# Low-half split for the dense units moved from GpSimd to VectorE, with VectorE's main and tail schedules unrolled and the expert-row gathers reissued in order over three buffers

A Trainium2 kernel in raw Bass, reviewed for correctness before it was run.

## The reference

~~~python
import math
import jax, jax.numpy as jnp
from jax import lax
import numpy as np
D_MODEL = 2048
BATCH = 1
SEQ = 512
DEPTH = 1
CHUNK = 64
Q_BLOCK = 128
HEAD_DIM = 128
N_FOX_HEADS = 8
N_SB_HEADS = 8
D_FOX = N_FOX_HEADS * HEAD_DIM
D_SB = N_SB_HEADS * HEAD_DIM
D_MIX = D_FOX + D_SB
D_IN = 4 * D_FOX + 3 * D_SB + N_FOX_HEADS
N_KEYS = 128
N_EXPERTS = N_KEYS * N_KEYS
PEER_HEADS = 8
PEER_TOPK = 16
PEER_DKEY = 256
PEER_HALF = PEER_DKEY // 2
PEER_TOK_BLOCK = 128
EPS = 1e-6
kernel_name = "fox_stickbreak_peer_hybrid_block"
def rmsnorm(x, g):
    xf = x.astype(jnp.float32)
    r = lax.rsqrt(jnp.mean(xf * xf, axis=-1, keepdims=True) + EPS)
    return (xf * r).astype(x.dtype) * g
def fox_block(q_blk, k_ctx, v_ctx, c_q, c_k, t0):
    logits = jnp.einsum('bhqd,bhkd->bhqk', q_blk, k_ctx,
                        preferred_element_type=jnp.float32) * (HEAD_DIM ** -0.5)
    logits = logits + c_q[..., :, None] - c_k[..., None, :]
    tq = t0 + jnp.arange(q_blk.shape[2])
    tk = jnp.arange(k_ctx.shape[2])
    mask = tk[None, :] <= tq[:, None]
    logits = jnp.where(mask, logits, -jnp.inf)
    p = jax.nn.softmax(logits, axis=-1)
    return jnp.einsum('bhqk,bhkd->bhqd', p.astype(v_ctx.dtype), v_ctx)
def stick_breaking_block(q_blk, k_ctx, v_ctx, t0):
    z = jnp.einsum('bhqd,bhkd->bhqk', q_blk, k_ctx,
                   preferred_element_type=jnp.float32) * (HEAD_DIM ** -0.5)
    tq = t0 + jnp.arange(q_blk.shape[2])
    tk = jnp.arange(k_ctx.shape[2])
    mask = tk[None, :] < tq[:, None]
    log_beta = jax.nn.log_sigmoid(z)
    log_1mb = jnp.where(mask, jax.nn.log_sigmoid(-z), 0.0)
    suffix = lax.cumsum(log_1mb, axis=3, reverse=True) - log_1mb
    a = jnp.where(mask, jnp.exp(log_beta + suffix), 0.0)
    return jnp.einsum('bhqk,bhkd->bhqd', a.astype(v_ctx.dtype), v_ctx)
def hybrid_mixer(xn, w_in, b_forget, q_norm_g, k_norm_g, w_out):
    B, S, _ = xn.shape
    proj = xn @ w_in
    def heads(t, n_heads):
        return t.reshape(B, S, n_heads, HEAD_DIM).transpose(0, 2, 1, 3)
    o = 0
    q_f = rmsnorm(heads(proj[..., o:o + D_FOX], N_FOX_HEADS), q_norm_g); o += D_FOX
    k_f = rmsnorm(heads(proj[..., o:o + D_FOX], N_FOX_HEADS), k_norm_g); o += D_FOX
    v_f = heads(proj[..., o:o + D_FOX], N_FOX_HEADS); o += D_FOX
    gate_f = jax.nn.sigmoid(proj[..., o:o + D_FOX]); o += D_FOX
    q_s = heads(proj[..., o:o + D_SB], N_SB_HEADS); o += D_SB
    k_s = heads(proj[..., o:o + D_SB], N_SB_HEADS); o += D_SB
    v_s = heads(proj[..., o:o + D_SB], N_SB_HEADS); o += D_SB
    f_logit = proj[..., o:o + N_FOX_HEADS].astype(jnp.float32) + b_forget
    log_f = jax.nn.log_sigmoid(f_logit)
    c = jnp.cumsum(log_f, axis=1).transpose(0, 2, 1)
    fox_out, sb_out = [], []
    for i in range(S // Q_BLOCK):
        t0 = i * Q_BLOCK
        end = t0 + Q_BLOCK
        fox_out.append(fox_block(q_f[:, :, t0:end], k_f[:, :, :end], v_f[:, :, :end],
                                 c[:, :, t0:end], c[:, :, :end], t0))
        sb_out.append(stick_breaking_block(q_s[:, :, t0:end], k_s[:, :, :end],
                                           v_s[:, :, :end], t0))
    fox = jnp.concatenate(fox_out, axis=2).transpose(0, 2, 1, 3).reshape(B, S, D_FOX)
    sb = jnp.concatenate(sb_out, axis=2).transpose(0, 2, 1, 3).reshape(B, S, D_SB)
    mixed = jnp.concatenate([fox * gate_f, sb], axis=-1)
    return mixed @ w_out
def peer_ffn(xn, w_pq, sub_keys, u, v):
    B, S, D = xn.shape
    T = B * S
    xt = xn.reshape(T, D)
    q = (xt @ w_pq).reshape(T, PEER_HEADS, 2, PEER_HALF)
    s = jnp.einsum('thcd,hcnd->thcn', q, sub_keys,
                   preferred_element_type=jnp.float32)
    s1, i1 = lax.top_k(s[:, :, 0], PEER_TOPK)
    s2, i2 = lax.top_k(s[:, :, 1], PEER_TOPK)
    cand = (s1[..., :, None] + s2[..., None, :]).reshape(T, PEER_HEADS, PEER_TOPK * PEER_TOPK)
    cidx = (i1[..., :, None] * N_KEYS + i2[..., None, :]).reshape(T, PEER_HEADS, PEER_TOPK * PEER_TOPK)
    top_s, pos = lax.top_k(cand, PEER_TOPK)
    idx = jnp.take_along_axis(cidx, pos, axis=-1)
    g = jax.nn.softmax(top_s, axis=-1).astype(xn.dtype)
    n_blk = T // PEER_TOK_BLOCK
    E = PEER_HEADS * PEER_TOPK
    def block(args):
        xb, ib, gb = args
        ub = u[ib]
        h = jax.nn.gelu(jnp.einsum('ted,td->te', ub, xb), approximate=False)
        vb = v[ib]
        return jnp.einsum('te,ted->td', gb * h, vb)
    out = lax.map(block, (xt.reshape(n_blk, PEER_TOK_BLOCK, D),
                          idx.reshape(n_blk, PEER_TOK_BLOCK, E),
                          g.reshape(n_blk, PEER_TOK_BLOCK, E)))
    return out.reshape(B, S, D)
def setup_inputs(seed: int = 0) -> dict:
    key = jax.random.key(seed)
    ks = jax.random.split(key, 14)
    f32 = jnp.float32
    nrm = lambda k, shape, scale: jax.random.normal(k, shape, f32) * scale
    return {
        "x": jax.random.normal(ks[0], (BATCH, SEQ, D_MODEL), f32),
        "attn_norm_g": 1.0 + nrm(ks[1], (DEPTH, D_MODEL), 0.02),
        "w_in": nrm(ks[2], (DEPTH, D_MODEL, D_IN), D_MODEL ** -0.5),
        "b_forget": 3.0 + nrm(ks[3], (DEPTH, N_FOX_HEADS), 0.5),
        "q_norm_g": 1.0 + nrm(ks[4], (DEPTH, HEAD_DIM), 0.02),
        "k_norm_g": 1.0 + nrm(ks[5], (DEPTH, HEAD_DIM), 0.02),
        "w_out": nrm(ks[6], (DEPTH, D_MIX, D_MODEL), D_MIX ** -0.5),
        "ffn_norm_g": 1.0 + nrm(ks[7], (DEPTH, D_MODEL), 0.02),
        "w_peer_q": nrm(ks[8], (DEPTH, D_MODEL, PEER_HEADS * PEER_DKEY), D_MODEL ** -0.5),
        "peer_sub_keys": nrm(ks[9], (DEPTH, PEER_HEADS, 2, N_KEYS, PEER_HALF), PEER_HALF ** -0.5),
        "peer_u": nrm(ks[10], (DEPTH, N_EXPERTS, D_MODEL), D_MODEL ** -0.5),
        "peer_v": nrm(ks[11], (DEPTH, N_EXPERTS, D_MODEL), PEER_HEADS ** -0.5),
    }
def reference(x, attn_norm_g, w_in, b_forget, q_norm_g, k_norm_g, w_out,
              ffn_norm_g, w_peer_q, peer_sub_keys, peer_u, peer_v):
    h = x
    for l in range(DEPTH):
        xn = rmsnorm(h, attn_norm_g[l])
        h = h + hybrid_mixer(xn, w_in[l], b_forget[l], q_norm_g[l], k_norm_g[l], w_out[l])
        hn = rmsnorm(h, ffn_norm_g[l])
        h = h + peer_ffn(hn, w_peer_q[l], peer_sub_keys[l], peer_u[l], peer_v[l])
    return h
_drawn_inputs = setup_inputs
def setup_inputs(seed=0):
    import zlib
    import numpy as np
    out = dict(_drawn_inputs(seed))
    spreads = {}
    factors = {'q_norm_g': 7.606, 'k_norm_g': 6.608}
    for name, (base, spread) in spreads.items():
        noise = np.random.default_rng([zlib.crc32(name.encode()), seed]).standard_normal(out[name].shape)
        drawn = base * np.exp(spread * noise) if base else spread * noise
        out[name] = __import__('jax').numpy.asarray(drawn.astype(out[name].dtype))
    for name, factor in factors.items():
        out[name] = (out[name] * factor).astype(out[name].dtype)
    return out
~~~

## The kernel before

This version passed the check below.

Parts that the change does not touch are left out, as marked.

~~~python
from contextlib import ExitStack
import concourse.bass as bass
from concourse import mybir
F32 = mybir.dt.float32
F32R = mybir.dt.float32r
BF16 = mybir.dt.bfloat16
U32 = mybir.dt.uint32
ALU = mybir.AluOpType
ACT = mybir.ActivationFunctionType
AX = mybir.AxisListType
P = 128
T = 512
D = 2048
TB = T // P
KC = D // P
HD = 128
NFOX = 8
NSB = 8
HEADS = NFOX + NSB
PH = 8
TOPK = 16
NKEYS = 128
GRP = 4
NGRP = NKEYS // GRP
CH = D // 512
LAG = 9
DB = TB - 1
TD = DB * P
NMAIN = NGRP - LAG
GT = 32
NGC = TD // GT
SLOTS = PH * TOPK
TILES0, TILES = 6, 10
GM = 5
GTAIL = (2, 1)
G_TAIL0 = GM * NMAIN
EPS = 1e-6
SCALE = float(HD) ** -0.5
LOWEST = -3.0e38
MASKED = -1.0e30
N_FOX = 1
N_SB = N_FOX + 4 * NFOX
N_OUT = N_SB + 3 * NSB
N_PQ = N_OUT + CH * (HEADS // 4)
N_PRO = N_PQ + 2 * PH
N_MAIN = N_PRO + GRP * LAG
N_TAIL = N_MAIN + 2 * GRP * NMAIN
N_END = N_TAIL + GRP * LAG
assert TILES0 + DB * TILES == GRP * LAG
assert G_TAIL0 + (LAG // 2) * sum(GTAIL) + 1 == SLOTS
M_PQ = N_OUT
M_PRO = M_PQ + 2 * PH
M_MAIN = M_PRO + GRP * LAG
MAIN_BUF = (0, 1, 2, 0, 1, 2, 0, 1, 2, 1)
TAIL_BUF = (0, 1, 2, 0, 1, 2)
MAIN_BACK = (4, 2, 4, 3, 3, 3, 3, 3, 3, 2)
TAIL_BACK = (3, 2, 3, 3, 3, 3)
TICKETS = 4
TOPK_STEPS = 21
FOX_OFF = [P * i * (i + 1) // 2 for i in range(TB + 1)]
COL_OFF = [0]
for _j in range(TB):
    COL_OFF.append(COL_OFF[-1] + P * (TB - _j))
TRI = FOX_OFF[TB]
def build(nc, x, attn_g, w_in, b_forget, q_g, k_g, w_out, ffn_g, ffn_row, w_pq, sub_keys, u, v, u_rows,
          v_rows, out):
    ctx = ExitStack()
    with ctx:
        def sb(name, shape, dt=F32):
            return ctx.enter_context(nc.sbuf_tensor(name, shape, dt))
        def sem(name):
            return ctx.enter_context(nc.semaphore(name))
        score_dram = nc.dram_tensor("score_scratch", [TB, P, 2 * PH * NKEYS], F32, kind="Internal").ap()
        gate_dram = nc.dram_tensor("gate_scratch", [NGC, P, NKEYS * GT], F32, kind="Internal").ap()
        act_dram = nc.dram_tensor("act_scratch", [NKEYS, P, TD], F32, kind="Internal").ap()
# ... lines 76 to 145 left out
        banks = [ctx.enter_context(nc.psum_tensor(f"bank{b}", [P, 512], F32)) for b in range(8)]
        gemm_bank = [banks[4], banks[5]]
        CHUNK_BANKS = [[banks[6], banks[7], banks[4], banks[5]], banks[0:4]]
        GATE_BANKS = [banks[6], banks[7], banks[3], banks[1]]
        DENSE_BANKS = [[banks[6], banks[7], banks[3]], banks[0:3]]
# ... lines 151 to 231 left out
        def load(sp, k, src, i=0, stride=0):
# ... lines 233 to 235 left out
            else:
                sp.wait_ge(lo_done, k - 1 + stride * i)
            sp.dma_start(raw[s][:], src).then_inc(raw_loaded[s], 16)
        def split_hi(act, k, i=0, stride=0):
            s = k % 2
            act.wait_ge(raw_loaded[s], 16 * (k // 2 + 1) + 8 * stride * i)
            if not (isinstance(i, int) and k + stride * i < 2):
                act.wait_ge(unit_done, k - 1 + stride * i)
            nc.scalar.activation(wh[s][:], raw[s][:], ACT.Copy).then_inc(hi_done, 1)
        def split_lo(pool, k, i=0, stride=0):
            s = k % 2
            pool.wait_ge(hi_done, k + 1 + stride * i)
            nc.gpsimd.tensor_tensor(wl[s][:], raw[s][:], wh[s][:].bitcast(F32),
                                    ALU.subtract).then_inc(lo_done, 1)
        def gemm(pe, k, m, i=0, stride=0, mstride=0, width=T, between=None):
            s, b = k % 2, m % 2
            w_h = wh[s][:].rearrange("p (c e) -> p c e", e=P)
            w_l = wl[s][:].rearrange("p (c e) -> p c e", e=P)
            pe.wait_ge(lo_done, k + 1 + stride * i)
            if not (isinstance(i, int) and m + mstride * i < 2):
                pe.wait_ge(freed[b], m // 2 + (mstride // 2) * i)
            dst = gemm_bank[b][:, 0:width]
            for c in range(KC):
# ... lines 259 to 262 left out
                if c == KC - 1:
                    last.then_inc(unit_done, 1)
                if between is not None and c % 2 == 1:
                    between(c // 2)
        def chunk_unit(pe, k, set_, first, final, a_hi, a_lo, prev, i=0, stride=0):
            s = k % 2
            w_h = wh[s][:].rearrange("p (e n) -> p e n", e=GRP)
            w_l = wl[s][:].rearrange("p (e n) -> p e n", e=GRP)
            pe.wait_ge(lo_done, k + 1 + stride * i)
            for e in range(GRP):
                for tb, bank in enumerate(set_):
# ... lines 274 to 283 left out
            mm.then_inc(unit_done, 1)
        def add_chunk(dve, k, done, c, set_, i=0, stride=0, dstride=0):
            for tb, bank in enumerate(set_):
                if tb < len(set_) - 1:
# ... lines 288 to 320 left out
        def norm_dve(dve, z):
# ... lines 322 to 340 left out
            def rest(n):
                g, a, tb = 16 * z + n, n % 4, n // 4
                dve.wait_ge(xh_done, g + 1)
                nc.vector.tensor_tensor(
                    xl[:, 4 * a:4 * a + 4, tb * P:(tb + 1) * P],
                    scaled[g % 2].rearrange("p (c t) -> p c t", c=4),
                    xh[:, 4 * a:4 * a + 4, tb * P:(tb + 1) * P].bitcast(F32),
                    ALU.subtract).then_inc(xl_done, 1)
            scale_rows(0)
            scale_rows(1)
# ... lines 351 to 360 left out
                for a in range(4):
                    g = 16 * z + 4 * tb + a
                    if tb >= 2:
                        pe.wait_ge(gained, g - 7)
                    bank = banks[(4 * tb + a) % 8]
                    for j in range(4):
                        c = 4 * a + j
                        mm = nc.tensor.transpose(bank[:, j * P:(j + 1) * P],
                                                 rows[tb % 2][:, c * P:(c + 1) * P], ident[:])
                    mm.then_inc(turned, 1)
        def zero(n):
            return isinstance(n, int) and n <= 0
        def in_main(j, g=0, ahead=0):
            b = MAIN_BUF[j]
            per = MAIN_BUF.count(b)
            return (g * len(MAIN_BUF) + (len(MAIN_BUF) * ahead + j), b,
                    g * per + (per * ahead + MAIN_BUF[:j].count(b) + 1), MAIN_BACK[j])
        def in_tail(j, i=0, ahead=0):
            b = TAIL_BUF[j]
            per = TAIL_BUF.count(b)
            return (i * len(TAIL_BUF) + (2 * G_TAIL0 + len(TAIL_BUF) * ahead + j), b,
                    i * per + (MAIN_BUF.count(b) * NMAIN + per * ahead + TAIL_BUF[:j].count(b) + 1), TAIL_BACK[j])
        def wait_from(eng, s, n):
            if not zero(n):
                eng.wait_ge(s, n)
        def evacuated(eng, m, i=0, ms=0):
            eng.wait_ge(freed[m % 2], m // 2 + 1 + (ms // 2) * i)
        def fox_at(buf, i):
            return buf[:, FOX_OFF[i]:FOX_OFF[i + 1]]
        def col_at(buf, j):
            return buf[:, COL_OFF[j]:COL_OFF[j + 1]]
        def mixed_at(h):
            if isinstance(h, int):
                return mixed[:, h * T:(h + 1) * T]
            return mixed[:, bass.ds(h * T, T)]
        @block.sync
        def _(sp):
# ... lines 398 to 423 left out
            sp.dma_start(keysT, sub_keys).then_inc(keys_loaded, 16)
            def store_scores(j0, i=0):
                j = j0 + 2 * i
                sp.wait_ge(score_out, j + 1)
                sp.dma_start(score_dram_j[j], s_out[j0 % 2].rearrange("p (b n) -> p b n", b=TB)
                             ).then_inc(score_stored[j0 % 2], 16)
            load(sp, N_PQ + 2, w_pq[2])
            with sp.Fori(0, 6) as i:
# ... lines 432 to 437 left out
            store_scores(13)
            load(sp, N_PRO + 1, u[1])
            store_scores(14)
            store_scores(15)
            def store_h(et, m, slot, i=0, ms=0):
                evacuated(sp, m, i, ms)
                sp.dma_start(act_dram[et], h_out[slot]).then_inc(h_stored[slot], 16)
            for s in range(2):
                sp.wait_ge(score_stored[s], 16 * PH)
            sp.sem_inc(gate_stored, 16)
            for s in range(2):
                sp.sem_inc(h_stored[s], 16)
            sp.sem_inc(gather_used, TICKETS)
            sp.wait_ge(xtok_done, 1)
            sp.dma_start(s_cur, score_dram[TB - 1]).then_inc(cur_loaded, 16)
            for k in range(TILES0):
                load(sp, N_PRO + k + 2, u[k + 2])
                if k:
                    store_h(k - 1, M_PRO + k - 1, (k - 1) % 2)
            sp.wait_ge(topk_step, TOPK_STEPS)
            sp.dma_start(s_cur, score_dram[0]).then_inc(cur_loaded, 16)
            with sp.Fori(0, DB) as t:
                for j in range(TILES):
                    k = TILES0 + j
                    load(sp, N_PRO + k + 2, u[t * TILES + (k + 2)], t, TILES)
# ... lines 463 to 466 left out
                    if j >= TILES - 4:
                        q = j - (TILES - 4)
                        sp.wait_ge(gate_out, t * 32 + (8 * q + 8 + len(GATE_BANKS)))
                        sp.dma_start(gate_dram[t * 4 + q], gate_piece).then_inc(gate_stored, 16)
            k = TILES0 + DB * TILES - 1
# ... lines 472 to 484 left out
            load_group(0)
            def main_sp(g, last):
                for k in range(8):
                    kk = k + 2
# ... lines 489 to 502 left out
                    if k == 5:
                        load_gates(g + 1)
            with sp.Fori(0, NMAIN - 1) as g:
                main_sp(g, False)
            main_sp(NMAIN - 1, True)
            def tail_sp(i, r):
                sp.wait_ge(w_lo, i * 8 + 4 * (NMAIN + r + 1))
                load_group(i * 2 + (NMAIN + 1 + r))
                for c in range(CH):
                    load(sp, N_TAIL + 4 * r + c + 2, v[i * 8 + (4 * NMAIN + 4 * r + c + 2)], i, 8)
            with sp.Fori(0, LAG // 2) as i:
                tail_sp(i, 0)
                tail_sp(i, 1)
            for n in range(2, CH):
                load(sp, N_END - CH + n, v[CH * NGRP - CH + n])
            out_t = out.rearrange("(b p) d -> p b d", p=P)
            for c in range(CH):
                sp.wait_ge(chunk_out, 24 + 3 * (4 * (NGRP - 1) + c + 1))
                sp.dma_start(out_t[:, 0:DB, c * 512:(c + 1) * 512],
                             acc[:, 0:DB, c * 512:(c + 1) * 512]).then_inc(y_stored, 16)
            sp.wait_ge(gather_used, TICKETS + 2 * SLOTS)
            sp.dma_start(out_t[:, DB, :], acc[:, DB, :]).then_inc(y_stored, 16)
            sp.wait_ge(y_stored, 16 * (CH + 1))
        @block.gpsimd
        def _(pool):
            nc.gpsimd.memset(ones[:], 1.0)
            nc.gpsimd.memset(neg_ones, -1.0)
            nc.gpsimd.memset(ident[:], 0.0)
            nc.gpsimd.memset(fox_mask, 0.0)
            nc.gpsimd.memset(eps[:], EPS)
            nc.gpsimd.memset(cl, 0.0)
            nc.gpsimd.memset(cr, 0.0).then_inc(const_base, 1)
            pool.wait_ge(const_base, 1)
            nc.gpsimd.memset(cl[32:40], -1.0)
            nc.gpsimd.memset(cr[0:PH], 1.0).then_inc(const_base, 1)
            pool.wait_ge(const_base, 2)
            nc.gpsimd.iota(iota128[:], [[1, P]], base=0, channel_multiplier=0,
                           allow_small_or_imprecise_dtypes=True)
            nc.gpsimd.iota(iota16[:], [[1, TOPK]], base=0, channel_multiplier=0,
                           allow_small_or_imprecise_dtypes=True)
            nc.gpsimd.affine_select(out=neg_tri, in_=neg_ones, compare_op=ALU.is_ge, fill=0.0,
                                    base=0, pattern=[[-1, P]], channel_multiplier=1)
            nc.gpsimd.affine_select(out=strict, in_=ones[:], compare_op=ALU.is_gt, fill=0.0,
                                    base=0, pattern=[[1, P]], channel_multiplier=-1)
            nc.gpsimd.affine_select(out=sb_mask, in_=fox_mask, compare_op=ALU.is_gt, fill=MASKED,
                                    base=0, pattern=[[1, P]], channel_multiplier=-1)
            nc.gpsimd.affine_select(out=ident[:], in_=ident[:], compare_op=ALU.not_equal, fill=1.0,
                                    base=0, pattern=[[-1, P]], channel_multiplier=1).then_inc(const_base, 1)
            pool.wait_ge(const_base, 3)
            nc.gpsimd.affine_select(out=fox_mask, in_=fox_mask, compare_op=ALU.is_ge, fill=MASKED,
                                    base=0, pattern=[[-1, P]], channel_multiplier=1)
            nc.gpsimd.tensor_copy(ident_b, ident[:]).then_inc(const_ready, 1)
            with pool.Fori(0, N_PRO // 2) as i:
                split_lo(pool, 0, i, 2)
                split_lo(pool, 1, i, 2)
            split_lo(pool, N_PRO - 1)
            split_lo(pool, N_PRO)
            with pool.Fori(0, (N_MAIN - N_PRO) // 2) as i:
                split_lo(pool, N_PRO + 1, i, 2)
                split_lo(pool, N_PRO + 2, i, 2)
            def gather(table, slot, place):
                q, b, _, back = place
                pool.wait_ge(gather_used, q + (TICKETS + 1 - back))
                nc.gpsimd.indirect_dma_start(
                    out=rows_g[b], out_offset=None, in_=table,
                    in_offset=bass.IndirectOffsetOnAxis(ap=g_idx[:, slot:slot + 1], axis=0)
                ).then_inc(gathered[b], 16)
            def group_gathers(s0, ns, place):
                def issue(j):
                    gather(u_rows if j < ns else v_rows, s0 + j % ns, place(j))
                return issue
            pool.wait_ge(gate_stored, 16 * NGC + 16)
            pool.wait_ge(chosen_done, 1)
            first = group_gathers(0, GM, in_main)
            first(0)
            def main_pool(g, nxt):
                mine = group_gathers(GM * g, GM, lambda j: in_main(j, g))
                for k in range(8):
                    split_lo(pool, N_MAIN + k + 1, g, 8)
                    for j in ((1, 2), (3,), (4,), (5, 6), (7,), (8,), (9,), ())[k]:
                        mine(j)
                nxt(0)
            for g in range(NMAIN - 1):
                main_pool(g, group_gathers(GM * (g + 1), GM, lambda j, g=g: in_main(j, g, 1)))
            main_pool(NMAIN - 1, group_gathers(G_TAIL0, GTAIL[0], in_tail))
            def tail_pool(i, nxt):
                even = group_gathers(G_TAIL0 + 3 * i, GTAIL[0], lambda j: in_tail(j, i))
                odd = group_gathers(G_TAIL0 + 3 * i + GTAIL[0], GTAIL[1], lambda j: in_tail(4 + j, i))
                for c in range(CH):
                    split_lo(pool, N_TAIL + c + 1, i, 8)
                    if c < CH - 1:
                        even(c + 1)
                odd(0)
                split_lo(pool, N_TAIL + CH + 1, i, 8)
                odd(1)
                for c in range(1, CH):
                    split_lo(pool, N_TAIL + CH + c + 1, i, 8)
                nxt(0)
            for i in range(LAG // 2 - 1):
                tail_pool(i, group_gathers(G_TAIL0 + 3 * (i + 1), GTAIL[0], lambda j, i=i: in_tail(j, i, 1)))
            final = group_gathers(SLOTS - 1, 1, lambda j: in_tail(j, LAG // 2))
            tail_pool(LAG // 2 - 1, final)
            split_lo(pool, N_END - 3)
            final(1)
            split_lo(pool, N_END - 2)
            split_lo(pool, N_END - 1)
        @block.scalar
        def _(act):
            act.wait_ge(const_ready, 1)
            act.wait_ge(x_loaded, 16 * TB)
            norm_act(act, 0)
            def forget_act():
                evacuated(act, 0)
                nc.scalar.activation(ftmp, flog, ACT.Abs).then_inc(act_step, 1)
                act.wait_ge(act_step, 1)
                nc.scalar.activation(ftmp, ftmp, ACT.Exp, scale=-1.0).then_inc(act_step, 1)
                act.wait_ge(act_step, 2)
                nc.scalar.activation(ftmp, ftmp, ACT.Ln, bias=ones[0:PH, 0:1]).then_inc(act_step, 1)
# ... lines 621 to 717 left out
            def query_out(k, m, i=0):
                act.wait_ge(unit_done, k + 1 + 2 * i)
                nc.scalar.activation(qp[(m - M_PQ) % 2], gemm_bank[m % 2][:],
                                     ACT.Copy).then_inc(freed[m % 2], 1)
            def query_slot(j, i, first):
                if not first:
                    act.wait_ge(score_done, 2 * i + j - 1)
# ... lines 725 to 730 left out
            with act.Fori(1, PH) as i:
                for j in (0, 1):
                    split_hi(act, N_PQ + j + 1, i, 2)
                    query_slot(j, i, False)
            def gelu_act(k, m, slot, et, i=0, ks=0, ets=0):
                act.wait_ge(unit_done, k + 1 + ks * i)
                act.wait_ge(h_stored[slot], 16 + 8 * (et - slot) + 8 * ets * i)
                nc.scalar.activation(h_out[slot], gemm_bank[m % 2][:, 0:TD], ACT.Gelu).then_inc(freed[m % 2], 1)
            def weight_exp(n):
                act.wait_ge(diff_done, n)
# ... lines 741 to 746 left out
            with act.Fori(0, DB) as t:
                for j in range(TILES):
# ... lines 749 to 753 left out
                    if j >= TILES - 4:
                        q = j - (TILES - 4)
                        act.wait_ge(gate_stored, t * 64 + 16 * (q + 1))
                        for b in range(8 * q, 8 * q + 8):
                            act.wait_ge(gate_done, t * 32 + b + 3)
                            nc.scalar.activation(
                                gate_piece.rearrange("p (i t) -> p t i", t=GT)[:, 4 * (b % 8):4 * (b % 8) + 4],
                                GATE_BANKS[b % 4][:].rearrange("p (t i) -> p t i", t=4),
                                ACT.Copy).then_inc(gate_out, 1)
            et = GRP * LAG - 1
            gelu_act(N_MAIN - 1, M_MAIN - 1, et % 2, et)
            def dots_gelu(ns, q, i=0, qs=0):
                act.wait_ge(gather_used, TICKETS + q + qs * i)
                nc.scalar.activation(dots[:, 0:ns], dots[:, 0:ns], ACT.Gelu).then_inc(dots_act, 1)
            def tail_w_act(i, r, first=False):
                if not first:
                    act.wait_ge(unit_done, i * 8 + (N_TAIL + 4 * (r - 1)))
                for j in range(GRP):
                    act.wait_ge(w_gated, i * 8 + (NMAIN + r) * 4 + j + 1)
                    nc.scalar.activation(xh[:, 4 * (r % 2) + j, 0:TD], h_grp[:, j * TD:(j + 1) * TD],
                                         ACT.Copy).then_inc(w_hi, 1)
            def main_act(g, last):
                for k in range(8):
                    if 1 <= k <= 4:
                        gelu_act(N_MAIN + k - 1, M_MAIN + k - 1, (GRP * LAG + k - 1) % 2, GRP * LAG + k - 1,
                                 g, 8, 4)
                    split_hi(act, N_MAIN + k + 1, g, 8)
                    for j in range(2 * k, 2 * k + 2) if k < 2 else ():
                        act.wait_ge(w_gated, g * 4 + j + 1)
                        if j == 0:
                            act.wait_ge(unit_done, g * 8 + N_MAIN)
                        nc.scalar.activation(gh[:, j * TD:(j + 1) * TD], h_grp[:, j * TD:(j + 1) * TD],
                                             ACT.Copy).then_inc(w_hi, 1)
                    if k == 4:
                        dots_gelu(GM, GM, g, 2 * GM)
                    if last and k == 5:
                        act.wait_ge(unit_done, N_TAIL - 4)
                        tail_w_act(0, 0, True)
            with act.Fori(0, NMAIN - 1) as g:
# ... lines 793 to 807 left out
        def _(dve):
# ... lines 809 to 816 left out
            def max_dve(p):
                for i in range(TB):
                    dve.wait_ge(logits_done, p * 4 + i + 1)
                    nc.vector.tensor_reduce(fox_stat[:, i:i + 1], banks[i][:, 0:(i + 1) * P], AX.X, ALU.max,
                                            negate=True).then_inc(nmax_done, 1)
            def prob_dve(p):
                for i in range(TB):
# ... lines 824 to 826 left out
                for i in range(TB):
                    dve.wait_ge(rsum_inv, p * 4 + i + 1)
                    nc.vector.tensor_scalar(fox_at(prob, i), fox_at(prob, i), fox_stat[:, 8 + i:9 + i],
                                            None, ALU.mult).then_inc(prob_done, 1)
            def vtok_dve(a):
                dve.wait_ge(vt_done, a + 1)
# ... lines 833 to 837 left out
            def gate_dve(p):
                dve.wait_ge(freed[0], p * 2 + 3)
                nc.vector.tensor_scalar(gT, gT, 1.0, None, ALU.add).then_inc(gate_step, 1)
                dve.wait_ge(gate_step, p * 2 + 1)
                nc.vector.reciprocal(gT, gT).then_inc(gate_step, 1)
# ... lines 843 to 845 left out
            def decay_dve(h):
                wait_from(dve, logits_done, h * 4)
                pick = sel[:, h:h + 1] if isinstance(h, int) else sel[:, bass.ds(h, 1)]
                nc.vector.tensor_scalar(cl[0:PH], csum, pick, None, ALU.mult)
                nc.vector.tensor_scalar(cr[32:32 + PH], csum, pick, None, ALU.mult).then_inc(c_ready, 1)
            def rms_dve(h):
                for c, buf in enumerate((q_sq, k_sq)):
                    dve.wait_ge(rms_done, h * 2 + c + 1)
                    nc.vector.reciprocal(buf, buf).then_inc(rinv_done, 1)
                for c, (buf, src, dst) in enumerate(((q_sq, q_raw, qn), (k_sq, k_raw, kn))):
                    dve.wait_ge(rinv_done, h * 2 + c + 1)
                    nc.vector.scalar_tensor_tensor(out=dst, in0=src, scalar=qk_gain[:, 2 - c:3 - c], in1=buf,
                                                   op0=ALU.mult, op1=ALU.mult).then_inc(qk_normed, 1)
            def fox_dve(h, p):
# ... lines 860 to 873 left out
                else:
                    dve.wait_ge(act_step, 3)
                    nc.vector.scalar_tensor_tensor(out=flog, in0=flog, scalar=0.0, in1=ftmp, op0=ALU.min,
                                                   op1=ALU.subtract).then_inc(dve_step, 1)
                    dve.wait_ge(dve_step, 1)
                    nc.vector.tensor_tensor_scan(csum, cr[0:PH], flog, 0.0, ALU.mult,
# ... lines 880 to 921 left out
            def mix_rest(k):
                dve.wait_ge(mix_hi, k + 1)
                nc.vector.tensor_tensor(xl[:, 4 * k:4 * k + 4, :].rearrange("p a b -> p (a b)"),
                                        mixed[:, k * D:(k + 1) * D],
                                        xh[:, 4 * k:4 * k + 4, :].rearrange("p a b -> p (a b)").bitcast(F32),
                                        ALU.subtract).then_inc(mix_lo, 1)
            mix_rest(0)
            mixed_dve(NSB - 1)
# ... lines 930 to 940 left out
            nc.vector.tensor_tensor(x_tok, rows[1], gain_row, ALU.mult).then_inc(xtok_done, 1)
            nc.vector.memset(stat[:, 13:14], 0.0).then_inc(gate_out, len(GATE_BANKS))
            nc.vector.memset(stat[:, 14:15], 0.0).then_inc(gate_done, 2)
            def score_out_dve(j, i=0):
# ... lines 945 to 950 left out
            with dve.Fori(1, PH) as i:
                score_out_dve(0, i)
                score_out_dve(1, i)
            def choice_dve(nth, t=None):
                count = [0]
                def step(ins):
                    count[0] += 1
                    ins.then_inc(topk_step, 1)
                    dve.wait_ge(topk_step, nth * TOPK_STEPS + count[0])
                halves = [(h, c) for h in range(PH) for c in range(2)]
                def s_of(h, c):
# ... lines 962 to 995 left out
                nc.vector.tensor_tensor(weight_h, best_h, best_h[:, :, 0:1].broadcast_to([P, PH, TOPK]),
                                        ALU.subtract).then_inc(diff_done, 1)
                nc.vector.tensor_scalar(pos2[:, 0:128], pos, 4, None, ALU.logical_shift_right)
                nc.vector.tensor_scalar(pos2[:, 128:256], pos, 15, None, ALU.bitwise_and)
# ... lines 1000 to 1030 left out
                for b in range(32):
# ... lines 1032 to 1036 left out
                    for j in range(4):
                        n = 4 * b + j
                        last = nc.vector.tensor_scalar(hot_gate[b % 2][:, j * P:(j + 1) * P], iota128[:],
                                                       slotT[:, 0, n:n + 1], slotT[:, 2, n:n + 1],
                                                       ALU.is_equal, ALU.mult)
                    last.then_inc(hot_done, 1)
                nc.vector.memset(stat[:, 15:16], 0.0).then_inc(chosen_done, 1)
            choice_dve(0)
            for t in range(DB):
                choice_dve(t + 1, t)
            def gate_mult(g):
                dve.wait_ge(grp_loaded, g * 32 + 32)
                for j in range(GRP):
                    mine = h_grp[:, j * TD:(j + 1) * TD].rearrange("p (c t) -> p c t", c=NGC)
                    nc.vector.tensor_tensor(
                        mine, mine, g_grp.rearrange("p (c e t) -> p c e t", c=NGC, e=GRP)[:, :, j, :],
                        ALU.mult).then_inc(w_gated, 1)
            def gate_rest(g, hi_of, lo_of):
                for j in range(GRP):
                    dve.wait_ge(w_hi, g * 4 + j + 1)
                    nc.vector.tensor_tensor(lo_of(j), h_grp[:, j * TD:(j + 1) * TD], hi_of(j).bitcast(F32),
                                            ALU.subtract).then_inc(w_lo, 1)
            def slots_of(buf, s0, ns, i, ss):
                s = i * ss + s0
                return buf[:, s:s + ns] if isinstance(s, int) else buf[:, bass.ds(s, ns)]
            def dot(j, place):
                q, b, filled, _ = place
                dve.wait_ge(gathered[b], filled * 16)
                nc.vector.tensor_tensor_reduce(out=rows_g[b], in0=rows_g[b], in1=x_tok, scale=1.0,
                                               scalar=0.0, op0=ALU.mult, op1=ALU.add,
                                               accum_out=dots[:, j:j + 1]).then_inc(gather_used, 1)
            def coefs(s0, ns, n, i=0, ss=0, gs=0):
                dve.wait_ge(dots_act, n + 1 + gs * i)
                nc.vector.tensor_tensor(dots[:, GM:GM + ns], dots[:, 0:ns], slots_of(g_wt, s0, ns, i, ss),
                                        ALU.mult).then_inc(coef_done, 1)
                dve.wait_ge(coef_done, n + 1 + gs * i)
            def add_row(j, place):
                q, b, filled, _ = place
                dve.wait_ge(gathered[b], filled * 16)
                dve.wait_ge(gather_used, q + TICKETS)
                nc.vector.scalar_tensor_tensor(out=acc[:, DB, :], in0=rows_g[b],
                                               scalar=dots[:, GM + j:GM + j + 1], in1=acc[:, DB, :],
                                               op0=ALU.mult, op1=ALU.add).then_inc(gather_used, 1)
            dve.wait_ge(chosen_done, 1)
            dve.wait_ge(gwt_done, 1)
            def tail_mult(i, r):
                gate_mult(i * 2 + (NMAIN + r))
            def tail_rest(i, r):
                b = 4 * (r % 2)
                gate_rest(i * 2 + (NMAIN + r), lambda j: xh[:, b + j, 0:TD], lambda j: xl[:, b + j, 0:TD])
            def main_dve(g, last):
                def d(j):
                    dot(j, in_main(j, g))
                def r(j):
                    add_row(j, in_main(GM + j, g))
                def chunk(c):
                    add_chunk(dve, N_MAIN + GRP + c, 12 + 2 * c, c, DENSE_BANKS[c % 2], g, 8, 8)
                gate_mult(g)
                d(0)
                gate_rest(g, lambda j: gh[:, j * TD:(j + 1) * TD], lambda j: gl[:, j * TD:(j + 1) * TD])
                for j in range(1, GM):
                    d(j)
                coefs(0, GM, 0, g, GM, 1)
                r(0)
                for c in range(CH):
                    if last and c == 1:
                        tail_mult(0, 0)
                    chunk(c)
                    if last and c == 1:
                        tail_rest(0, 0)
                    r(c + 1)
            with dve.Fori(0, NMAIN - 1) as g:
                main_dve(g, False)
            main_dve(NMAIN - 1, True)
            def tail_dve(i, r):
                ns, s0 = GTAIL[r], G_TAIL0 + r * GTAIL[0]
                j0 = 4 * r
                tail_mult(i, r + 1)
                for c in range(CH):
                    if c == 2:
                        coefs(s0, ns, NMAIN + r, i, 3, 2)
                    if 2 <= c < ns + 2:
                        add_row(c - 2, in_tail(j0 + ns + c - 2, i))
                    add_chunk(dve, N_TAIL + 4 * r + c, 12 + 8 * (NMAIN + r) + 2 * c, c, DENSE_BANKS[c % 2], i,
                              8, 16)
                    if c == 0:
                        dot(0, in_tail(j0, i))
                        tail_rest(i, r + 1)
                        if ns > 1:
                            dot(1, in_tail(j0 + 1, i))
            with dve.Fori(0, LAG // 2 - 1) as i:
                tail_dve(i, 0)
                tail_dve(i, 1)
            tail_dve(LAG // 2 - 1, 0)
            tail_dve(LAG // 2 - 1, 1)
            s0 = SLOTS - 1
            dot(0, in_tail(0, LAG // 2))
            for c in range(CH):
                if c == 2:
                    coefs(s0, 1, NGRP - 1)
                    add_row(0, in_tail(1, LAG // 2))
                add_chunk(dve, N_END - CH + c, 12 + 8 * (NGRP - 1) + 2 * c, c, DENSE_BANKS[c % 2])
        @block.tensor
        def _(pe):
            pe.wait_ge(const_ready, 1)
            norm_pe(pe, 0)
            pe.wait_ge(xl_done, 16)
            gemm(pe, 0, 0)
            def sumsq_pe(h):
                for c, buf in enumerate((q_sq, k_sq)):
                    pe.wait_ge(sq_done, h * 2 + c + 1)
                    if c == 0:
                        wait_from(pe, pt_out, h * 4)
                    nc.tensor.matmul(banks[c][:], ones[:], buf, start=True, stop=True).then_inc(ss_done, 1)
            def logits_pe(p):
                pe.wait_ge(qk_normed, p * 2 + 2)
                pe.wait_ge(c_ready, p + 1)
                for i in range(TB):
# ... lines 1155 to 1159 left out
                    nc.tensor.matmul(banks[i][:, qs], ident_b, fox_mask, start=False,
                                     stop=True).then_inc(logits_done, 1)
            def vturn_pe(a, k, i=0, stride=0):
                evacuated(pe, k, i, stride)
# ... lines 1164 to 1200 left out
            def z_pe(s, k, i=0):
# ... lines 1202 to 1207 left out
                for j in range(TB):
                    nc.tensor.matmul(banks[j][:, 0:(TB - j) * P], kn[:, j * P:(j + 1) * P], qn[:, j * P:T],
                                     start=True, stop=True).then_inc(zt_done, 1)
            def tri_pe(s):
                pe.wait_ge(sp_done, s * 8 + 8)
                for j in range(TB):
# ... lines 1214 to 1218 left out
                    nc.tensor.matmul(banks[j][:, 0:P], ident_b, sb_mask, start=False, stop=True,
                                     skip_group_check=True).then_inc(tri_done, 1)
            def stick_pair_pe(i, peeled):
                for r in range(2):
# ... lines 1223 to 1247 left out
            with pe.Fori(0, 2) as w:
                for r in range(2):
                    for q in range(4):
                        pe.wait_ge(mix_lo, q + 1)
                        chunk_unit(pe, N_OUT + 4 * r + q, CHUNK_BANKS[r], q == 0, q == 3,
                                   lambda e: xh[:, 4 * q + e, :], lambda e: xl[:, 4 * q + e, :],
                                   lambda tb: pe.wait_ge(chunk_out, w * 8 + 4 * r + tb + 1), w, 8)
            norm_pe(pe, 1)
            pe.wait_ge(xl_done, 32)
# ... lines 1257 to 1287 left out
            with pe.Fori(0, DB) as t:
                for j in range(TILES):
# ... lines 1290 to 1298 left out
                    gemm(pe, N_PRO + TILES0 + j, M_PRO + TILES0 + j, t, TILES, TILES, TD,
                         between if q >= 0 else None)
            pe.wait_ge(gate_out, DB * 32 + len(GATE_BANKS))
            def v_chunk(k, d, c, a_hi, a_lo, i, stride, dstride):
                chunk_unit(pe, k, DENSE_BANKS[c % 2], True, True, a_hi, a_lo,
                           lambda tb: pe.wait_ge(chunk_out, 19 + 3 * d + tb + 3 * dstride * i), i, stride)
            with pe.Fori(0, NMAIN) as g:
                for k in range(GRP):
# ... lines 1307 to 1311 left out
            def tail_pe(i, r):
                pe.wait_ge(w_lo, i * 8 + 4 * (NMAIN + r + 1))
                w = 4 * (r % 2)
                for c in range(CH):
# ... lines 1316 to 1321 left out
_INS = ["x", "attn_g", "w_in", "b_forget", "q_g", "k_g", "w_out", "ffn_g", "ffn_row", "w_pq",
        "sub_keys", "u", "v", "u_rows", "v_rows"]
def kernel(x, attn_norm_g, w_in, b_forget, q_norm_g, k_norm_g, w_out, ffn_norm_g, w_peer_q,
# ... lines 1325 to 1361 left out
    for name in _INS:
        a = np.ascontiguousarray(data[name])
        arrays[f"in_{name}"] = a
        args.append(nc.dram_tensor(f"in_{name}", a.shape, mybir.dt.from_np(a.dtype), kind="ExternalInput").ap())
    args.append(nc.dram_tensor("out_y", (T, D), F32, kind="ExternalOutput").ap())
# ... lines 1367 to 1371 left out
~~~

## The change

From unit N_MAIN + 1 on, VectorE computes each weight tile's low half. GpSimd then does nothing but issue the 256 row gathers, back to back, into a plain ring of three buffers. One running index, `turn_of`, replaces the hand-made buffer and distance tables and the ticket offset on `gather_used`. The VectorE main and tail loops are unrolled so that splits, dots, row updates and chunk additions can be interleaved unit by unit.

~~~diff
--- before.py
+++ after.py
@@ -50,13 +50,15 @@
 assert G_TAIL0 + (LAG // 2) * sum(GTAIL) + 1 == SLOTS
 M_PQ = N_OUT
 M_PRO = M_PQ + 2 * PH
 M_MAIN = M_PRO + GRP * LAG
-MAIN_BUF = (0, 1, 2, 0, 1, 2, 0, 1, 2, 1)
-TAIL_BUF = (0, 1, 2, 0, 1, 2)
-MAIN_BACK = (4, 2, 4, 3, 3, 3, 3, 3, 3, 2)
-TAIL_BACK = (3, 2, 3, 3, 3, 3)
-TICKETS = 4
+ROW_BUFS = 3
+MAIN_SLOTS = [range(GM * g, GM * g + GM) for g in range(NMAIN)]
+TAIL_SLOTS = []
+for _r in range(LAG):
+    _s = TAIL_SLOTS[-1].stop if TAIL_SLOTS else G_TAIL0
+    TAIL_SLOTS.append(range(_s, _s + (GTAIL[_r % 2] if _r < LAG - 1 else 1)))
+GROUP_SLOTS = MAIN_SLOTS + TAIL_SLOTS
 TOPK_STEPS = 21
 FOX_OFF = [P * i * (i + 1) // 2 for i in range(TB + 1)]
 COL_OFF = [0]
 for _j in range(TB):
@@ -369,18 +371,10 @@
                                                  rows[tb % 2][:, c * P:(c + 1) * P], ident[:])
                     mm.then_inc(turned, 1)
         def zero(n):
             return isinstance(n, int) and n <= 0
-        def in_main(j, g=0, ahead=0):
-            b = MAIN_BUF[j]
-            per = MAIN_BUF.count(b)
-            return (g * len(MAIN_BUF) + (len(MAIN_BUF) * ahead + j), b,
-                    g * per + (per * ahead + MAIN_BUF[:j].count(b) + 1), MAIN_BACK[j])
-        def in_tail(j, i=0, ahead=0):
-            b = TAIL_BUF[j]
-            per = TAIL_BUF.count(b)
-            return (i * len(TAIL_BUF) + (2 * G_TAIL0 + len(TAIL_BUF) * ahead + j), b,
-                    i * per + (MAIN_BUF.count(b) * NMAIN + per * ahead + TAIL_BUF[:j].count(b) + 1), TAIL_BACK[j])
+        def turn_of(r, j, second):
+            return 2 * GROUP_SLOTS[r].start + second * len(GROUP_SLOTS[r]) + j
         def wait_from(eng, s, n):
             if not zero(n):
                 eng.wait_ge(s, n)
         def evacuated(eng, m, i=0, ms=0):
@@ -446,9 +440,8 @@
                 sp.wait_ge(score_stored[s], 16 * PH)
             sp.sem_inc(gate_stored, 16)
             for s in range(2):
                 sp.sem_inc(h_stored[s], 16)
-            sp.sem_inc(gather_used, TICKETS)
             sp.wait_ge(xtok_done, 1)
             sp.dma_start(s_cur, score_dram[TB - 1]).then_inc(cur_loaded, 16)
             for k in range(TILES0):
                 load(sp, N_PRO + k + 2, u[k + 2])
@@ -519,9 +512,9 @@
             for c in range(CH):
                 sp.wait_ge(chunk_out, 24 + 3 * (4 * (NGRP - 1) + c + 1))
                 sp.dma_start(out_t[:, 0:DB, c * 512:(c + 1) * 512],
                              acc[:, 0:DB, c * 512:(c + 1) * 512]).then_inc(y_stored, 16)
-            sp.wait_ge(gather_used, TICKETS + 2 * SLOTS)
+            sp.wait_ge(gather_used, 2 * SLOTS)
             sp.dma_start(out_t[:, DB, :], acc[:, DB, :]).then_inc(y_stored, 16)
             sp.wait_ge(y_stored, 16 * (CH + 1))
         @block.gpsimd
         def _(pool):
@@ -559,54 +552,22 @@
             split_lo(pool, N_PRO)
             with pool.Fori(0, (N_MAIN - N_PRO) // 2) as i:
                 split_lo(pool, N_PRO + 1, i, 2)
                 split_lo(pool, N_PRO + 2, i, 2)
-            def gather(table, slot, place):
-                q, b, _, back = place
-                pool.wait_ge(gather_used, q + (TICKETS + 1 - back))
-                nc.gpsimd.indirect_dma_start(
-                    out=rows_g[b], out_offset=None, in_=table,
-                    in_offset=bass.IndirectOffsetOnAxis(ap=g_idx[:, slot:slot + 1], axis=0)
-                ).then_inc(gathered[b], 16)
-            def group_gathers(s0, ns, place):
-                def issue(j):
-                    gather(u_rows if j < ns else v_rows, s0 + j % ns, place(j))
-                return issue
             pool.wait_ge(gate_stored, 16 * NGC + 16)
             pool.wait_ge(chosen_done, 1)
-            first = group_gathers(0, GM, in_main)
-            first(0)
-            def main_pool(g, nxt):
-                mine = group_gathers(GM * g, GM, lambda j: in_main(j, g))
-                for k in range(8):
-                    split_lo(pool, N_MAIN + k + 1, g, 8)
-                    for j in ((1, 2), (3,), (4,), (5, 6), (7,), (8,), (9,), ())[k]:
-                        mine(j)
-                nxt(0)
-            for g in range(NMAIN - 1):
-                main_pool(g, group_gathers(GM * (g + 1), GM, lambda j, g=g: in_main(j, g, 1)))
-            main_pool(NMAIN - 1, group_gathers(G_TAIL0, GTAIL[0], in_tail))
-            def tail_pool(i, nxt):
-                even = group_gathers(G_TAIL0 + 3 * i, GTAIL[0], lambda j: in_tail(j, i))
-                odd = group_gathers(G_TAIL0 + 3 * i + GTAIL[0], GTAIL[1], lambda j: in_tail(4 + j, i))
-                for c in range(CH):
-                    split_lo(pool, N_TAIL + c + 1, i, 8)
-                    if c < CH - 1:
-                        even(c + 1)
-                odd(0)
-                split_lo(pool, N_TAIL + CH + 1, i, 8)
-                odd(1)
-                for c in range(1, CH):
-                    split_lo(pool, N_TAIL + CH + c + 1, i, 8)
-                nxt(0)
-            for i in range(LAG // 2 - 1):
-                tail_pool(i, group_gathers(G_TAIL0 + 3 * (i + 1), GTAIL[0], lambda j, i=i: in_tail(j, i, 1)))
-            final = group_gathers(SLOTS - 1, 1, lambda j: in_tail(j, LAG // 2))
-            tail_pool(LAG // 2 - 1, final)
-            split_lo(pool, N_END - 3)
-            final(1)
-            split_lo(pool, N_END - 2)
-            split_lo(pool, N_END - 1)
+            def gather(table, slot, n):
+                if n >= ROW_BUFS:
+                    pool.wait_ge(gather_used, n - ROW_BUFS + 1)
+                nc.gpsimd.indirect_dma_start(
+                    out=rows_g[n % ROW_BUFS], out_offset=None, in_=table,
+                    in_offset=bass.IndirectOffsetOnAxis(ap=g_idx[:, slot:slot + 1], axis=0)
+                ).then_inc(gathered[n % ROW_BUFS], 16)
+            for r in range(NGRP):
+                for j, slot in enumerate(GROUP_SLOTS[r]):
+                    gather(u_rows, slot, turn_of(r, j, False))
+                for j, slot in enumerate(GROUP_SLOTS[r]):
+                    gather(v_rows, slot, turn_of(r, j, True))
         @block.scalar
         def _(act):
             act.wait_ge(const_ready, 1)
             act.wait_ge(x_loaded, 16 * TB)
@@ -762,9 +723,9 @@
                                 ACT.Copy).then_inc(gate_out, 1)
             et = GRP * LAG - 1
             gelu_act(N_MAIN - 1, M_MAIN - 1, et % 2, et)
             def dots_gelu(ns, q, i=0, qs=0):
-                act.wait_ge(gather_used, TICKETS + q + qs * i)
+                act.wait_ge(gather_used, q + qs * i)
                 nc.scalar.activation(dots[:, 0:ns], dots[:, 0:ns], ACT.Gelu).then_inc(dots_act, 1)
             def tail_w_act(i, r, first=False):
                 if not first:
                     act.wait_ge(unit_done, i * 8 + (N_TAIL + 4 * (r - 1)))
@@ -1055,88 +1016,111 @@
                 for j in range(GRP):
                     dve.wait_ge(w_hi, g * 4 + j + 1)
                     nc.vector.tensor_tensor(lo_of(j), h_grp[:, j * TD:(j + 1) * TD], hi_of(j).bitcast(F32),
                                             ALU.subtract).then_inc(w_lo, 1)
-            def slots_of(buf, s0, ns, i, ss):
-                s = i * ss + s0
-                return buf[:, s:s + ns] if isinstance(s, int) else buf[:, bass.ds(s, ns)]
-            def dot(j, place):
-                q, b, filled, _ = place
-                dve.wait_ge(gathered[b], filled * 16)
+            def lo(k):
+                dve.wait_ge(hi_done, k + 1)
+                nc.vector.tensor_tensor(wl[k % 2][:], raw[k % 2][:], wh[k % 2][:].bitcast(F32),
+                                        ALU.subtract).then_inc(lo_done, 1)
+            def dot(r, j):
+                n = turn_of(r, j, False)
+                b = n % ROW_BUFS
+                dve.wait_ge(gathered[b], 16 * (n // ROW_BUFS + 1))
                 nc.vector.tensor_tensor_reduce(out=rows_g[b], in0=rows_g[b], in1=x_tok, scale=1.0,
                                                scalar=0.0, op0=ALU.mult, op1=ALU.add,
                                                accum_out=dots[:, j:j + 1]).then_inc(gather_used, 1)
-            def coefs(s0, ns, n, i=0, ss=0, gs=0):
-                dve.wait_ge(dots_act, n + 1 + gs * i)
-                nc.vector.tensor_tensor(dots[:, GM:GM + ns], dots[:, 0:ns], slots_of(g_wt, s0, ns, i, ss),
+            def coefs(r):
+                slots_r = GROUP_SLOTS[r]
+                ns = len(slots_r)
+                dve.wait_ge(dots_act, r + 1)
+                nc.vector.tensor_tensor(dots[:, GM:GM + ns], dots[:, 0:ns], g_wt[:, slots_r.start:slots_r.stop],
                                         ALU.mult).then_inc(coef_done, 1)
-                dve.wait_ge(coef_done, n + 1 + gs * i)
-            def add_row(j, place):
-                q, b, filled, _ = place
-                dve.wait_ge(gathered[b], filled * 16)
-                dve.wait_ge(gather_used, q + TICKETS)
+            def add_row(r, j):
+                n = turn_of(r, j, True)
+                b = n % ROW_BUFS
+                dve.wait_ge(gathered[b], 16 * (n // ROW_BUFS + 1))
+                if j == 0:
+                    dve.wait_ge(coef_done, r + 1)
+                if n:
+                    dve.wait_ge(gather_used, n)
                 nc.vector.scalar_tensor_tensor(out=acc[:, DB, :], in0=rows_g[b],
                                                scalar=dots[:, GM + j:GM + j + 1], in1=acc[:, DB, :],
                                                op0=ALU.mult, op1=ALU.add).then_inc(gather_used, 1)
             dve.wait_ge(chosen_done, 1)
             dve.wait_ge(gwt_done, 1)
-            def tail_mult(i, r):
-                gate_mult(i * 2 + (NMAIN + r))
-            def tail_rest(i, r):
+            def main_chunk(g, c):
+                add_chunk(dve, N_MAIN + 8 * g + GRP + c, 12 + 8 * g + 2 * c, c, DENSE_BANKS[c % 2])
+            def main_lo(g, k):
+                lo(N_MAIN + 8 * g + k)
+            def main_rest(g):
+                gate_rest(g, lambda j: gh[:, j * TD:(j + 1) * TD], lambda j: gl[:, j * TD:(j + 1) * TD])
+            def tail_rest(r):
                 b = 4 * (r % 2)
-                gate_rest(i * 2 + (NMAIN + r), lambda j: xh[:, b + j, 0:TD], lambda j: xl[:, b + j, 0:TD])
-            def main_dve(g, last):
-                def d(j):
-                    dot(j, in_main(j, g))
-                def r(j):
-                    add_row(j, in_main(GM + j, g))
-                def chunk(c):
-                    add_chunk(dve, N_MAIN + GRP + c, 12 + 2 * c, c, DENSE_BANKS[c % 2], g, 8, 8)
+                gate_rest(NMAIN + r, lambda j: xh[:, b + j, 0:TD], lambda j: xl[:, b + j, 0:TD])
+            dve.wait_ge(lo_done, N_MAIN + 1)
+            for g in range(NMAIN):
+                if g:
+                    main_chunk(g - 1, 3)
+                main_lo(g, 1)
+                if g:
+                    add_row(g - 1, 4)
                 gate_mult(g)
-                d(0)
-                gate_rest(g, lambda j: gh[:, j * TD:(j + 1) * TD], lambda j: gl[:, j * TD:(j + 1) * TD])
-                for j in range(1, GM):
-                    d(j)
-                coefs(0, GM, 0, g, GM, 1)
-                r(0)
-                for c in range(CH):
-                    if last and c == 1:
-                        tail_mult(0, 0)
-                    chunk(c)
-                    if last and c == 1:
-                        tail_rest(0, 0)
-                    r(c + 1)
-            with dve.Fori(0, NMAIN - 1) as g:
-                main_dve(g, False)
-            main_dve(NMAIN - 1, True)
-            def tail_dve(i, r):
-                ns, s0 = GTAIL[r], G_TAIL0 + r * GTAIL[0]
-                j0 = 4 * r
-                tail_mult(i, r + 1)
-                for c in range(CH):
-                    if c == 2:
-                        coefs(s0, ns, NMAIN + r, i, 3, 2)
-                    if 2 <= c < ns + 2:
-                        add_row(c - 2, in_tail(j0 + ns + c - 2, i))
-                    add_chunk(dve, N_TAIL + 4 * r + c, 12 + 8 * (NMAIN + r) + 2 * c, c, DENSE_BANKS[c % 2], i,
-                              8, 16)
-                    if c == 0:
-                        dot(0, in_tail(j0, i))
-                        tail_rest(i, r + 1)
-                        if ns > 1:
-                            dot(1, in_tail(j0 + 1, i))
-            with dve.Fori(0, LAG // 2 - 1) as i:
-                tail_dve(i, 0)
-                tail_dve(i, 1)
-            tail_dve(LAG // 2 - 1, 0)
-            tail_dve(LAG // 2 - 1, 1)
-            s0 = SLOTS - 1
-            dot(0, in_tail(0, LAG // 2))
-            for c in range(CH):
-                if c == 2:
-                    coefs(s0, 1, NGRP - 1)
-                    add_row(0, in_tail(1, LAG // 2))
-                add_chunk(dve, N_END - CH + c, 12 + 8 * (NGRP - 1) + 2 * c, c, DENSE_BANKS[c % 2])
+                main_lo(g, 2)
+                main_rest(g)
+                dot(g, 0)
+                main_lo(g, 3)
+                dot(g, 1)
+                dot(g, 2)
+                main_lo(g, 4)
+                dot(g, 3)
+                dot(g, 4)
+                main_lo(g, 5)
+                coefs(g)
+                add_row(g, 0)
+                main_chunk(g, 0)
+                main_lo(g, 6)
+                add_row(g, 1)
+                if g == NMAIN - 1:
+                    gate_mult(NMAIN)
+                main_chunk(g, 1)
+                main_lo(g, 7)
+                if g == NMAIN - 1:
+                    tail_rest(0)
+                add_row(g, 2)
+                main_chunk(g, 2)
+                main_lo(g, 8)
+                add_row(g, 3)
+            def tail_chunk(r, c):
+                add_chunk(dve, N_TAIL + 4 * r + c, 12 + 8 * (NMAIN + r) + 2 * c, c, DENSE_BANKS[c % 2])
+            for r in range(LAG):
+                gr = NMAIN + r
+                ns = len(GROUP_SLOTS[gr])
+                if r:
+                    tail_chunk(r - 1, 3)
+                else:
+                    main_chunk(NMAIN - 1, 3)
+                lo(N_TAIL + 4 * r + 1)
+                if r == 0:
+                    add_row(NMAIN - 1, 4)
+                if r < LAG - 1:
+                    gate_mult(gr + 1)
+                tail_chunk(r, 0)
+                lo(N_TAIL + 4 * r + 2)
+                dot(gr, 0)
+                if r < LAG - 1:
+                    tail_rest(r + 1)
+                tail_chunk(r, 1)
+                lo(N_TAIL + 4 * r + 3)
+                if ns > 1:
+                    dot(gr, 1)
+                coefs(gr)
+                add_row(gr, 0)
+                tail_chunk(r, 2)
+                if r < LAG - 1:
+                    lo(N_TAIL + 4 * r + 4)
+                if ns > 1:
+                    add_row(gr, 1)
+            tail_chunk(LAG - 1, 3)
         @block.tensor
         def _(pe):
             pe.wait_ge(const_ready, 1)
             norm_pe(pe, 0)
~~~

## The check

The check is the build for the chip, then a run in the instruction-level simulator with its race detector on. The run must end, and the outputs must be finite and agree with the reference within bounds. The ways it can end:

A. it passes
B. a data race: two accesses to the same memory (SBUF, PSUM or DRAM) that nothing orders, a PSUM bank conflict among them
C. a semaphore race: a wait that different increments can meet, or an increment or clear that is not ordered with a wait and can change what the wait sees
D. deadlock or hang: instructions wait on each other for ever, whether the build finds the cycle, the simulator stops, or the run times out
E. NaN or inf turns up in an output or on the way
F. wrong values: finite, but they differ from the reference by more than the check allows
G. a read of memory that was never written or still holds another tile's data, or an access out of bounds
H. the build refuses the kernel: no space, an operand or instruction that the hardware rules do not allow, or a check of the builder such as low-precision accumulation
I. the chip stops the program with an error

## The review, before the run

**VectorE order against the other engines (riskiest).** `lo(k)` waits for `hi_done >= k+1`. So anything ScalarE does before that `split_hi` must not need a VectorE instruction placed later.

Main group, with unit offsets from N_MAIN+8g:
- ScalarE at k=0 and k=1 needs `gate_mult(g)`. It stands before `main_lo(g, 2)`, and `main_rest(g)` follows that split.
- At k=4 `dots_gelu` comes after `split_hi` of +5 and needs five dots. All five precede `main_lo(g, 5)`, and `coefs(g)` follows it.
- Chunk c is unit +4+c and needs lo(+4+c). Chunk 0 comes after `main_lo(g, 5)`, chunk 1 after 6, chunk 2 after 7, and chunk 3 in the next trip after 8.
- In its own wait, SP's load of unit k+2 needs only lo(k).
- In the last group, ScalarE's k=5 block needs `gate_mult(NMAIN)`. It precedes `main_lo(g, 7)`, whose `split_hi` comes after that block.

Tail, N = N_TAIL+4r:
- `gate_mult(gr + 1)` needs SP's `load_group`, whose wait is `w_lo >= 4*(NMAIN+r+1)`. `tail_rest(r)` met that one round earlier.
- `dot(gr, 1)` comes after lo(N+3). This is safe only if ScalarE's tail `dots_gelu` comes after `split_hi` of N+3. That code is not shown.
- If it sat after `split_hi` of N+2, a two-slot group would lock: lo(N+3) would wait for hi(N+3), that for the gelu, and that for dot 1. Placing `coefs` after lo(N+3) mirrors the main group, where `coefs` follows the split ScalarE makes just before the gelu.
- In the last group the one dot comes after lo(N_END-2), so that gelu must not precede `split_hi` of N_END-2.

This is the place that deserves the least trust.

**`lo_done`, two producers.** GpSimd covers units 0 to N_MAIN. `dve.wait_ge(lo_done, N_MAIN + 1)` orders VectorE's increments after GpSimd's. VectorE then does N_MAIN+1 to N_MAIN+184 = N_TAIL, then four per tail round and three in the last, ending at N_TAIL+35 = N_END-1. No unit is missing or repeated.

**`raw`, `wh`, `wl`.** hi(k) waited for unit k-2, so `wl[k % 2]` is free when `lo` writes it. SP reloads `raw` only after lo(k-2). Dtypes match the existing `gate_rest` form.

**Gather ring.**
- Tail lengths are 2,1,2,1,2,1,2,1,1 = 13, and 115+13 = 128.
- `turn_of` numbers 0 to 255 in both GpSimd's issue order and VectorE's use order. `add_row(g-1, 4)` precedes `dot(g, 0)`.
- Gather n waits for `gather_used >= n-2`, which means use n-3 is finished. `gathered[b]` therefore has one transfer in flight, and 16*(n//3+1) is exact.
- With the tickets gone, `dots_gelu` waits for 10g+5. By the same numbering the tail needs 232+6i, 235+6i and 255, which the old indices also gave. The final wait of 256 matches.

**Early gathers.** The first three are now issued at once, where turns 1 and 2 used to follow a split. `gate_stored` at 16*12+16 still precedes them. It implies the last gate piece has left SBUF, hence all choice and one-hot work is done. Any prologue alias of `rows_g` should be dead.

**Same-engine dependencies.** The Trainium skill's VectorE page warns that back-to-back VectorE instructions do not make a read after write safe.
- `coefs` to `add_row` has the `coef_done` wait.
- The `acc[:, DB, :]` chain waits for `gather_used >= n`.
- Rewriting `dots[:, GM:]` is ordered through `dots_act`, which needs all earlier uses.
- `acc` chunks are ordered through TensorE's wait for `chunk_out` of the chunk two back.

**PSUM.** Bank sets and `add_chunk` counts are unchanged: 12+8g+2c in main, 12+8(NMAIN+r)+2c in the tail. Per the Trainium skill's PSUM page, two engines on one bank would raise an error; the same semaphores still separate them.

**Numerics and build.** The arithmetic is the same and the order of additions into `acc` is the same. No removed name survives in the shown lines.

Chances: A 70%, B 6%, C 3%, D 15%, E 1%, F 2%, G 1%, H 2%, I 0%.

Forecast: A

## The result

The version passed the check. It also gave the right result on a Trainium2 chip.

## An earlier try

An earlier version of this change failed with a semaphore race:

~~~text
SemaphoreRace: DVE (I-4915) increments semaphore 107:lo_done from 126 to 127 and is not ordered after PE (I-12101)'s wait for it >= 126, which can be met by Pool (I-868) (incremented it to 126) and also by this update: on hardware the wait may pass after either.
~~~

From that version to this one:

~~~diff
--- before.py
+++ after.py
@@ -1050,18 +1050,19 @@
             def main_chunk(g, c):
                 add_chunk(dve, N_MAIN + 8 * g + GRP + c, 12 + 8 * g + 2 * c, c, DENSE_BANKS[c % 2])
             def main_lo(g, k):
                 lo(N_MAIN + 8 * g + k)
             def main_rest(g):
                 gate_rest(g, lambda j: gh[:, j * TD:(j + 1) * TD], lambda j: gl[:, j * TD:(j + 1) * TD])
             def tail_rest(r):
                 b = 4 * (r % 2)
                 gate_rest(NMAIN + r, lambda j: xh[:, b + j, 0:TD], lambda j: xl[:, b + j, 0:TD])
+            dve.wait_ge(lo_done, N_MAIN + 1)
             for g in range(NMAIN):
                 if g:
                     main_chunk(g - 1, 3)
                 main_lo(g, 1)
                 if g:
                     add_row(g - 1, 4)
                 gate_mult(g)
                 main_lo(g, 2)
                 main_rest(g)
~~~

## Why

**Two producers of `lo_done`.** The earlier try decides this place. It differed by one line, `dve.wait_ge(lo_done, N_MAIN + 1)`, and was stopped with a semaphore race.

N_MAIN is 125. GpSimd splits units 0 to 125, so its last increment takes `lo_done` to 126. VectorE's first split is unit 126, and it takes the value to 127. TensorE waits for 126 before it reads `wl[1]` for unit 125.

Without the added line, VectorE's first `lo` waits only for `hi_done >= 127`. ScalarE's `split_hi` of unit 126 needs `unit_done >= 125`, which means that unit 124 has finished. Neither wait says that GpSimd has finished unit 125.

VectorE's increment could therefore make the 126 in GpSimd's place, and TensorE would read an unfinished `wl[1]`. SP's load of unit 127 also waits for 126, so it could overwrite `raw[1]` under GpSimd. The tool message names TensorE's wait. The SP consequence is read from `load`.

With the line, 126 can come only from GpSimd, and every VectorE increment follows it. The wait makes no cycle: GpSimd's last splits precede its gathers in code, and the units they feed need no later VectorE instruction in the lines shown. VectorE adds 184 splits in main and 8*4+3 = 35 in the tail. The total is 126+219 = 345 = N_END.

**VectorE's place in the ring of engines.** `lo(k)` now waits for ScalarE, and ScalarE waits for VectorE's dots and gate products.

In main, five dots precede `main_lo(g, 5)`, and `coefs(g)` follows it. `dots_gelu` stands after `split_hi` of +5 in ScalarE's code, so both sides can go on. A dot placed after `main_lo(g, 6)` would hang: ScalarE would hold at `dots_gelu` before `split_hi` of +6, while VectorE waited for that split (not run).

For the tail, ScalarE's order is among the lines left out. The run ended, so it fits `dot(gr, 1)` after `lo(N_TAIL + 4 * r + 3)`.

**Row buffers.** Gather n waits for `gather_used >= n - ROW_BUFS + 1`, so use n-3 is done before buffer n % 3 is refilled. One transfer per buffer is then in flight, and `16 * (n // ROW_BUFS + 1)` is exact. A wait one lower would let a gather overwrite a row still being read (not run).

`turn_of` numbers 0 to 255 in the order of both engines. Only VectorE now increments `gather_used`, so dropping the ticket offset is consistent: ScalarE's main wait is 10g+5, and SP's last is 256.

**Same-engine reads.** `coefs` to the first row update is ordered by `dve.wait_ge(coef_done, r + 1)`. The chain on `acc[:, DB, :]` is ordered by `dve.wait_ge(gather_used, n)`. The Trainium skill's VectorE page says that back-to-back VectorE instructions do not by themselves make such a read safe. Leaving either wait out was not run.

**Not settled.** Only the `lo_done` wait was taken out in a run. The other orderings rest on the code and on a clean race detector. What earlier data shares memory with `rows_g` is not in the lines shown.

## On a chip

A simulator pass leaves open whether the chip's own timing exposes an order the detector does not model; here a Trainium2 run also gave the right result, which the result states. One right run does not show every interleaving. Whether the change is faster is not shown.

## The review in hindsight

The forecast was right. The step that decided it was "`dve.wait_ge(lo_done, N_MAIN + 1)` orders VectorE's increments after GpSimd's": the earlier try, without that line, failed exactly there.

The review stated the ordering but did not work out what the line prevents. With N_MAIN = 125 the visible waits would have shown it: `hi_done >= 127` implies `unit_done >= 125`, which does not cover unit 125, so nothing else held VectorE's first increment behind GpSimd's last. That is a thin argument, not a wrong one.

It placed the least trust in the order of ScalarE's tail, whose lines are left out, and named the order that would be safe. The run ended, so that order is the one present, or one equally safe. The ring arithmetic and the unit count, N_MAIN+1 to N_END-1 with none missing or repeated, stand as written.

## What to carry to other kernels

When work on a counting semaphore moves from one engine to another part of the way through, check the hand-over value: is the new producer's first increment ordered after the old one's last? A wait on the new producer's own inputs need not give that order, and the count does not say whose increment filled it. Here, one missing wait at the hand-over was a semaphore race, and adding it was the only difference between the failing version and the passing one.
